# A change to a kernel

A Trainium2 kernel in Tile for eight cores. Each change is traced through the code before it is run; then its result is given, and at the end why.

## The inputs

From the reference program:

~~~python
D_MODEL = 1024
BATCH = 1
SEQ = 1024
DEPTH = 2
GRID_W = 64
CTX_LEN = 256
N_MIXERS = 2
MIXER_MLA = 0
MIXER_CONV = 1
N_HEADS = 8
QK_NOPE = 128
QK_ROPE = 64
V_HEAD = 128
Q_LORA = 256
KV_LORA = 128
CONV_W = 3
D_FF = ((8 * D_MODEL + 3 * 256 - 1) // (3 * 256)) * 256
ROPE_THETA = 10000.0
NORM_EPS = 1e-6
Q_BLOCK = 128
ATTN_SCALE = 1.0 / math.sqrt(QK_NOPE + QK_ROPE)
N_MLA_LAYERS = (DEPTH + N_MIXERS - 1) // N_MIXERS
N_CONV_LAYERS = DEPTH // N_MIXERS
kernel_name = "hybrid_mla_shortconv_dit_block"
_drawn_inputs = setup_float32
def setup_float32(seed: int = 0) -> dict:
    key = jax.random.key(0)
    ks = jax.random.split(key, 24)
    f32 = jnp.float32
    def nrm(k, shape, scale):
        return jax.random.normal(k, shape, f32) * scale
    def gain(k, shape):
        return 1.0 + 0.02 * jax.random.normal(k, shape, f32)
    d = D_MODEL
    return {
        "x": nrm(ks[0], (BATCH, SEQ, d), 1.0),
        "c": nrm(ks[1], (BATCH, d), 1.0),
        "ctx": nrm(ks[2], (BATCH, CTX_LEN, d), 1.0),
        "c_ctx": nrm(ks[3], (d,), 1.0),
        "ada_w": nrm(ks[4], (DEPTH, d, 6 * d), 0.5 * d ** -0.5),
        "ada_b": nrm(ks[5], (DEPTH, 6 * d), 0.02),
        "norm_mix": gain(ks[6], (DEPTH, d)),
        "norm_ffn": gain(ks[7], (DEPTH, d)),
        "mla_w_dq": nrm(ks[8], (N_MLA_LAYERS, d, Q_LORA), d ** -0.5),
        "mla_q_norm": gain(ks[9], (N_MLA_LAYERS, Q_LORA)),
        "mla_w_uq": nrm(ks[10], (N_MLA_LAYERS, Q_LORA, N_HEADS * (QK_NOPE + QK_ROPE)), Q_LORA ** -0.5),
        "mla_w_dkv": nrm(ks[11], (N_MLA_LAYERS, d, KV_LORA + QK_ROPE), d ** -0.5),
        "mla_kv_norm": gain(ks[12], (N_MLA_LAYERS, KV_LORA)),
        "mla_w_ukv": nrm(ks[13], (N_MLA_LAYERS, KV_LORA, N_HEADS * (QK_NOPE + V_HEAD)), KV_LORA ** -0.5),
        "mla_w_o": nrm(ks[14], (N_MLA_LAYERS, N_HEADS * V_HEAD, d), (N_HEADS * V_HEAD) ** -0.5),
        "conv_w_in": nrm(ks[15], (N_CONV_LAYERS, d, 3 * d), d ** -0.5),
        "conv_w": nrm(ks[16], (N_CONV_LAYERS, CONV_W, d), CONV_W ** -0.5),
        "conv_w_out": nrm(ks[17], (N_CONV_LAYERS, d, d), d ** -0.5),
        "ffn_w_gate": nrm(ks[18], (DEPTH, d, D_FF), d ** -0.5),
        "ffn_w_up": nrm(ks[19], (DEPTH, d, D_FF), d ** -0.5),
        "ffn_w_down": nrm(ks[20], (DEPTH, D_FF, d), D_FF ** -0.5),
        "final_norm": gain(ks[21], (d,)),
    }
def setup_float32(seed=0):
    import zlib
    import numpy as np
    out = dict(_drawn_inputs(seed))
    spreads = {}
    factors = {'ctx': 6.91,
     'norm_mix': 4.946,
     'norm_ffn': 6.331,
     'mla_q_norm': 8.0,
     'mla_kv_norm': 8.0,
     'final_norm': 2.752}
    for name, (base, spread) in spreads.items():
        noise = np.random.default_rng([zlib.crc32(name.encode()), seed]).standard_normal(out[name].shape)
        drawn = base * np.exp(spread * noise) if base else spread * noise
        out[name] = __import__('jax').numpy.asarray(drawn.astype(out[name].dtype))
    for name, factor in factors.items():
        out[name] = (out[name] * factor).astype(out[name].dtype)
    return out
def setup_inputs():
    return {k: jnp.asarray(v).astype(jnp.bfloat16) for k, v in setup_float32(0).items()}
~~~

## The kernel

This version passes the check below. Parts that the changes do not touch are left out, as marked.

~~~python
import math
import numpy as np
from concourse import bass, mybir
from concourse.masks import make_identity
from concourse.replica_groups import (
    PhysicalAddress,
    get_dma_mask_from_physical,
    logical_to_physical_core_id,
)
A8 = ("core_a", "core_b", "hbm")
DT = mybir.dt
F32, BF, HF = DT.float32, DT.bfloat16, DT.float16
ALU = mybir.AluOpType
AF = mybir.ActivationFunctionType
AX = mybir.AxisListType
PSUM = bass.MemoryType.PSUM
D, T, C, H, FF = 1024, 128, 32, 8, 2816
TC = T + C
NKEY = 8 * TC
SCALE = 1.0 / math.sqrt(192.0)
EPS = 1e-6
GROUPS = [list(range(8))]
def input_shard_spec():
    return {
        "x": (None, A8, None),
        "ctx": (None, A8, None),
        "c": (None, A8),
        "c_ctx": (A8,),
        "ada_w": (None, A8, None),
        "ffn_w_gate": (None, None, "hbm"),
        "ffn_w_up": (None, None, "hbm"),
        "ffn_w_down": (None, "hbm", None),
    }
def rope_tables():
    n = np.arange(1024)
    freqs = (10000.0 ** (-np.arange(16, dtype=np.float64) / 16)).astype(np.float32)
    row = (n // 64).astype(np.float32)[:, None] * freqs
    col = (n % 64).astype(np.float32)[:, None] * freqs
    cos = np.concatenate([np.cos(row), np.cos(row), np.cos(col), np.cos(col)], 1).T
    sin = np.concatenate([-np.sin(row), np.sin(row), -np.sin(col), np.sin(col)], 1).T
# ... lines 41 to 49 left out
def kernel(tc, ins, outs):
# ... lines 51 to 54 left out
    SYNC = mybir.DependencyInfo(mybir.DependencyClass.Sync, mybir.DependencyReason.DATA)
    def after(dma, other):
        tc.add_manual_dep(dma.ins, other.ins.name, SYNC, reason="order of DMA queue")
    with ExitStack() as es:
        es.enter_context(tc.manual_schedule(engines=None))
        const = es.enter_context(tc.sbuf_pool(name="const", bufs=1))
        acts = es.enter_context(tc.sbuf_pool(name="acts", bufs=1))
        wk = es.enter_context(tc.sbuf_pool(name="wk", bufs=2))
        wk1 = es.enter_context(tc.sbuf_pool(name="wk1", bufs=1))
        ws = es.enter_context(tc.sbuf_pool(name="ws", bufs=9))
        es2 = es.enter_context(ExitStack())
        early = es2.enter_context(tc.sbuf_pool(name="early", bufs=1))
        cc2 = const.tile([128, 2], BF, name="cc2")
        aw0 = early.tile([128, 2048], BF, name="aw0")
        xrow = early.tile([128, 1024], BF, name="xrow")
        crow = early.tile([32, 1024], BF, name="crow")
        prmA = early.tile([96, 128], BF, name="prmA")
        prmB = early.tile([67, 128], BF, name="prmB")
        wdkv = early.tile([128, 8, 192], BF, name="wdkv")
        tab = early.tile([128, 448], HF, name="tab")
        wdq = early.tile([128, 8, 256], BF, name="wdq")
        wuq = early.tile([128, 2, 1536], BF, name="wuq")
        wukv = early.tile([128, 2048], BF, name="wukv")
# ... lines 78 to 88 left out
        ev0 = early.tile([128, 9, 32], F32, name="ev0")
        ev1 = acts.tile([128, 8, 32], F32, name="ev1")
        kvall = acts.tile([128, 2, 8, TC], HF, name="kvall")
# ... lines 92 to 95 left out
        idn = const.tile([128, 128], BF, name="idn")
        make_identity(nc, idn[:])
        ones = const.tile([128, 128], BF, name="ones")
        nc.vector.memset(ones[:], 1.0)
        avg = {n: const.tile([128, 128], BF, name=f"avg{n}") for n in (128, 256, D)}
        zeros = const.tile([128, 512], BF, name="zeros")
        nc.vector.memset(zeros[:], 0.0)
        eps = const.tile([128, 1], F32, name="eps")
        nc.vector.memset(eps[:], EPS)
        idh = const.tile([128, 128], HF, name="idh")
        nc.vector.tensor_copy(out=idh[:], in_=idn[:])
        for n in avg:
            nc.vector.memset(avg[n][:], 1.0 / n)
        ssx = early.tile([128, 4], F32, name="ssx")
        nc.vector.memset(ssx[:], 1.0)
# ... lines 111 to 118 left out
        colA = const.tile([128, 96], F32, name="colA")
        colB = const.tile([128, 67], F32, name="colB")
        mod0 = const.tile([128, 16, 2], F32, name="mod0")
        mod1 = const.tile([128, 80], F32, name="mod1")
# ... lines 123 to 125 left out
        cvd = const.tile([128, 24, 128], BF, name="cvd")
        loads = []
        def chunk(src, nk, ncol):
            t = ws.tile([128, 4096], BF, name="wst", tag="wst")
            v = t[:, 0 : nk * ncol].rearrange("p (k n) -> p k n", k=nk)
            d = nc.sync.dma_start(out=v, in_=src)
            if len(loads) >= 3:
                after(d, loads[-3])
            loads.append(d)
            return v
        def rstd_of(ms, width):
            lnv = wk.tile([128, 160], F32, name="lnv", tag="lnv")
            nc.scalar.activation(lnv[:, 0:width], ms, AF.Ln, bias=eps[:])
            r = wk.tile([128, 160], F32, name="rstd", tag="rstd")
            nc.scalar.activation(r[:, 0:width], lnv[:, 0:width], AF.Exp, scale=-0.5)
            return r[:, 0:width]
        GRP = ((0, 4), (4, 6), (6, 8))
        GRP4 = ((0, 4), (4, 6), (6, 7), (7, 8))
        sq = wk1.tile([128, 8, T], BF, name="sq")
        xab = wk1.tile([128, 8, 130], BF, name="xab")
        def update(x_out, x_in, y, a, b, gate, A, B):
            if a == 0 and A is not None:
                nc.vector.tensor_copy(out=xab[:, :, 128], in_=B)
            for n in range(a, b):
                nc.vector.scalar_tensor_tensor(
                    out=x_out[:, n, :], in0=y(n), scalar=gate[:, n : n + 1], in1=x_in[:, n, :], op0=ALU.mult, op1=ALU.add
                )
            if a == 0 and A is not None:
                for n in range(0, b, 2):
                    nc.gpsimd.tensor_scalar(
                        out=xab[:, n, 0:128], in0=x_out[:, n, :], scalar1=A[:, n : n + 1], scalar2=None, op0=ALU.mult
                    )
            for n in range(a, b, 2):
                if a == 0 and A is not None:
                    nc.scalar.activation(
                        xab[:, n + 1, 0:128], x_out[:, n + 1, :], AF.Identity, scale=A[:, n + 1 : n + 2]
                    )
                m = min(n + 2, b)
                nc.scalar.activation(sq[:, n:m, :], x_out[:, n:m, :], AF.Square)
            if a > 0 and A is not None:
                for n in range(a, b):
                    nc.vector.tensor_scalar(
                        out=xab[:, n, 0:128], in0=x_out[:, n, :], scalar1=A[:, n : n + 1], scalar2=None, op0=ALU.mult
                    )
        FAST = (1, 0, 3, 2, 4, 5, 6, 7)
        def normed(dst, x, A, B, ws_, ps_):
            ss = bank(5)
            def sums(ks):
                for k in ks:
                    nc.tensor.matmul(ss[:, 0:T], lhsT=avg[D][:], rhs=sq[:, k, :], start=k == 0, stop=k == 7)
            for i, k in enumerate(FAST):
                for w_, p_ in zip(ws_, ps_):
# ... lines 178 to 184 left out
                if i == 3:
                    sums(range(4, 8))
            r = rstd_of(ss[:, 0:T], T)
            xr = wk1.tile([128, 8, T], F32, name="xr", tag="xr")
            for k in range(8):
                nc.vector.scalar_tensor_tensor(
                    out=xr[:, k, :], in0=x[:, k, :], scalar=A[:, k : k + 1], in1=r, op0=ALU.mult, op1=ALU.mult
                )
                nc.scalar.activation(dst[:, k, :], xr[:, k, :], AF.Identity, bias=B[:, k : k + 1])
            return r
        def unscaled(p_, r, tag):
            v = p_[:, 0:387].rearrange("p (j t) -> p j t", t=129)
            t = wk1.tile([128, 3, T], F32, name=tag, tag=tag)
            b_ = wk1.tile([128, 3], F32, name=tag + "b", tag=tag + "b")
            nc.vector.tensor_tensor(
                out=t[:], in0=v[:, :, 0:128], in1=r.unsqueeze(1).to_broadcast([128, 3, T]), op=ALU.mult
            )
            nc.vector.tensor_copy(out=b_[:], in_=v[:, :, 128])
            return t, b_
        fresh = []
        def opened(i):
            p_ = bank(i)
            fresh.append(p_)
            return p_
        def first(p_):
            for n, f in enumerate(fresh):
                if f is p_:
                    del fresh[n]
                    return True
            return False
        def first_tiles(outs_, src):
            for k in range(8):
                for p_, c_, w_, j in outs_:
                    nc.tensor.matmul(
                        tilecol(p_, c_), lhsT=w_[:, k, j * 128 : j * 128 + 128], rhs=src[:, k, :],
                        start=first(p_), stop=k == 7, skip_group_check=True,
                    )
        def tilecol(p_, j):
            return p_[:, j * 128 : j * 128 + 128]
        xc = acts.tile([128, 8, T], BF, name="xc")
        xA = acts.tile([128, 8, T], F32, name="xA")
        qabs = acts.tile([128, 8, T], HF, name="qabs")
        qr2 = acts.tile([128, 8, T], HF, name="qr2")
        ckvk = acts.tile([128, 10, 128], HF, name="ckvk")
        oT = acts.tile([128, 8, 128], HF, name="oT")
        qsc = const.tile([128, 2], F32, name="qsc")
        ps = es.enter_context(tc.tile_pool(name="ps", bufs=1, space=PSUM))
        def bank(i, dt=F32):
            return ps.tile(
                [128, 2048 // mybir.dt.size(dt)], dt, name=f"b{i}", tag=f"b{i}_{mybir.dt.size(dt)}", offset=i * 2048
            )
        def busy(n, i, w=512):
            p_ = bank(i)
            for _ in range(n):
                nc.tensor.matmul(p_[:, 0:w], lhsT=ones[:], rhs=zeros[:, 0:w], start=True, stop=True)
        if True:
            ce = early.tile([128, 2], F32, name="ce")
            nc.scalar.activation(ce[:], cc2[:], AF.Exp, scale=-1.0)
            nc.vector.tensor_scalar(out=ce[:], in0=ce[:], scalar1=1.0, scalar2=None, op0=ALU.add)
            cr = early.tile([128, 2], F32, name="cr")
            nc.vector.reciprocal(out=cr[:], in_=ce[:])
            cs = early.tile([128, 2], F32, name="cs")
            nc.vector.tensor_tensor(out=cs[:], in0=cc2[:], in1=cr[:], op=ALU.mult)
            c4 = const.tile([128, 2, 2], BF, name="c4")
            nc.vector.tensor_copy(out=c4[:, :, 0], in_=cs[:])
# ... lines 250 to 258 left out
            snd0 = early.tile([128, 32], F32, name="snd0")
# ... lines 260 to 278 left out
            sqj = early.tile([128, 512], BF, name="sqj")
            sqv = early.tile([128, 512], BF, name="sqv")
            lnx = early.tile([128, 2], F32, name="lnx")
            rx = early.tile([128, 2], F32, name="rx")
            xs = early.tile([128, 1024], HF, name="xs")
            cs_ = early.tile([32, 1024], HF, name="cs_")
            def squares_a(row, n_, c_):
                nc.scalar.activation(sqj[0:n_, :], row[:, 0:512], AF.Square, accum_out=ssx[0:n_, c_ : c_ + 1])
            def squares_v(row, n_, c_):
                nc.vector.scalar_tensor_tensor(
                    out=sqv[0:n_, :], in0=row[:, 512:1024], scalar=1.0, in1=row[:, 512:1024], op0=ALU.mult, op1=ALU.mult,
                    accum_out=ssx[0:n_, c_ + 2 : c_ + 3],
                )
            def total(n_, c_):
                nc.vector.tensor_tensor(
                    out=ssx[0:n_, c_ : c_ + 1], in0=ssx[0:n_, c_ : c_ + 1], in1=ssx[0:n_, c_ + 2 : c_ + 3], op=ALU.add
                )
            def rows_rstd(n_, c_):
                o_ = lnx[0:n_, c_ : c_ + 1]
                nc.scalar.activation(o_, ssx[0:n_, c_ : c_ + 1], AF.Ln, bias=eps[0:n_, :], scale=1.0 / D)
                nc.scalar.activation(rx[0:n_, c_ : c_ + 1], o_, AF.Exp, scale=-0.5)
            squares_a(xrow, 128, 1)
            squares_v(xrow, 128, 1)
# ... lines 302 to 312 left out
            nc.gpsimd.tensor_scalar(
                out=ev0[:, 8, 16:32], in0=ev0[:, 8, 16:32], scalar1=1.0, scalar2=None, op0=ALU.add
            )
            px = bank(7, BF)
# ... lines 317 to 319 left out
            for o_ in (384, 0):
                n_ = 640 if o_ else 384
                nc.vector.tensor_scalar(
                    out=xs[:, o_ : o_ + n_], in0=xrow[:, o_ : o_ + n_], scalar1=rx[:, 1:2], scalar2=None, op0=ALU.mult
                )
            XR = [bank(0, HF), bank(1, HF)]
            for k in (3, 4, 5, 6, 7, 0, 1, 2):
                nc.tensor.transpose(XR[k > 2][:, k * 128 : k * 128 + 128], xs[:, k * 128 : k * 128 + 128], idh[:])
            nc.scalar.activation(cs_[:], crow[:], AF.Identity, scale=rx[0:32, 0:1])
            XRc = bank(2, HF)
            for k in range(8):
                nc.tensor.transpose(XRc[:, k * 32 : k * 32 + 32], cs_[:, k * 128 : k * 128 + 128], idh[0:32, 0:32])
# ... lines 332 to 338 left out
            A0 = early.tile([128, 8, 2], F32, name="A0")
            nc.vector.tensor_tensor(
                out=A0[:], in0=mod0[:, 8:16, :], in1=nmix[0].unsqueeze(2).to_broadcast([128, 8, 2]), op=ALU.mult
            )
            h0 = early.tile([128, 8, TC], HF, name="h0")
            xcr = early.tile([128, 8, 32], F32, name="xcr")
            def h0_tile(k):
                src = XR[k > 2][:, k * 128 : k * 128 + 128]
                if k < 3:
                    nc.vector.tensor_scalar(
                        out=h0[:, k, 0:T], in0=src, scalar1=A0[:, k, 0:1], scalar2=mod0[:, k, 0:1],
                        op0=ALU.mult, op1=ALU.add,
                    )
                else:
                    nc.scalar.activation(h0[:, k, 0:T], src, AF.Identity, bias=mod0[:, k, 0:1], scale=A0[:, k, 0:1])
            for k in (3, 4, 0, 5, 1, 6, 2, 7):
                h0_tile(k)
            nc.vector.tensor_tensor(
                out=xcr[:], in0=XRc, in1=A0[:, :, 1:2].to_broadcast([128, 8, 32]), op=ALU.mult
            )
            nc.vector.tensor_tensor(
                out=h0[:, :, T:TC], in0=xcr[:], in1=mod0[:, 0:8, 1:2].to_broadcast([128, 8, 32]), op=ALU.add
            )
            wkr = early.tile([128, 8, 2, 128], BF, name="wkr")
# ... lines 363 to 371 left out
                    nc.vector.tensor_copy(out=dst[:, :, :, b, :], in_=src[:, :, :, 1 - b, :])
            nc.vector.tensor_copy(out=colB[:, 16:67], in_=pt[:, 16:67])
            pk = [bank(3 + i, F32)[:, 0:160] for i in range(3)]
            KO = (3, 4, 0, 5, 1, 6, 2, 7)
            pq_ = opened(2)
            pq = pq_[:, 0:256].rearrange("p (j t) -> p j t", j=2)
            def q_latent(ks):
                for k in ks:
                    for j in range(2):
                        nc.tensor.matmul(
                            pq[:, j, :], lhsT=wdq[:, k, j * 128 : j * 128 + 128], rhs=h0[:, k, 0:T],
                            start=first(pq_), stop=k == KO[7], skip_group_check=True,
                        )
            for i, k in enumerate(KO):
                nc.tensor.matmul(pk[0], lhsT=wdkv[:, k, 0:128], rhs=h0[:, k, :], start=i == 0, stop=i == 7)
            sqk = wk.tile([128, 160], BF, name="sqk", tag="sqk")
            nc.scalar.activation(sqk[:], pk[0], AF.Square)
            ssk = bank(6, F32)
            for k in range(8):
                nc.tensor.matmul(pk[1], lhsT=wkr[:, k, 0, :], rhs=h0[:, k, :], start=k == 0, stop=k == 7)
                if k == 6:
                    nc.tensor.matmul(ssk[:, 0:TC], lhsT=avg[128][:], rhs=sqk[:], start=True, stop=True)
            for k in range(8):
                nc.tensor.matmul(pk[2], lhsT=wkr[:, k, 1, :], rhs=h0[:, k, :], start=k == 0, stop=k == 7)
            q_latent(KO)
            wukT = early.tile([128, 8, 128], BF, name="wukT")
            pw = bank(1, BF)
            for h in range(8):
                nc.tensor.transpose(pw[:, h * 128 : h * 128 + 128], wukv[:, h * 256 : h * 256 + 128], idn[:])
            rk = rstd_of(ssk[:, 0:TC], TC)
            nc.scalar.copy(out=wukT[:, 0:4, :].rearrange("p h n -> p (h n)"), in_=pw[:, 0:512])
            kvs = early.tile([128, 2, TC], HF, name="kvs")
            t1 = wk.tile([128, 160], F32, name="t1", tag="t1")
            nc.vector.tensor_tensor(out=t1[:], in0=pk[1], in1=tab[:, 0:160], op=ALU.mult)
            t2 = wk.tile([128, 160], F32, name="t2", tag="t2")
            nc.vector.tensor_tensor(out=t2[:], in0=pk[2], in1=tab[:, 160:320], op=ALU.mult)
            nc.vector.scalar_tensor_tensor(
                out=kvs[:, 0, :], in0=pk[0], scalar=kvw, in1=rk, op0=ALU.mult, op1=ALU.mult
            )
            gate1 = nc.vector.tensor_tensor(out=kvs[:, 1, :], in0=t1[:], in1=t2[:], op=ALU.add)
            qa = early.tile([128, 2, 128], HF, name="qa")
            for j in range(2):
                nc.vector.tensor_scalar(
                    out=qa[:, j, :], in0=pq[:, j, :], scalar1=qnw[:, j : j + 1], scalar2=None, op0=ALU.mult
                )
            inc = cc.remote_dma_broadcast_einops(
                kvall[:], kvs[:], remote_sem=cc.sems[1], repeat="R p a f -> S p a R f"
            )
            cc.wait_inc(cc.sems[1], inc, acquire=[kvall[:]])
            aw1 = []
            for a_, b_, n_ in ((0, 2048, 4096), (1, 0, 4096), (1, 4096, 2048)):
                aw1.append(chunk(ins["ada_w"][a_, :, b_ : b_ + n_].unsqueeze(1), 1, n_))
            after(loads[0], gate1)
            wor = ins["mla_w_o"][0].rearrange("(k p) n -> p k n", p=128)
            wo = [chunk(wor[:, j * 4 : j * 4 + 4, :], 4, 1024) for j in range(2)]
            wqr = early.tile([128, 2, 8, 128], BF, name="wqr")
            wuq_h = wuq[:].rearrange("p k (h n) -> p k h n", h=8)
            for g in range(2):
                hs = slice(g * 4, g * 4 + 4)
                eng = nc.gpsimd if g else nc.vector
                for k in range(2):
                    eng.tensor_copy(out=wqr[:, k, hs, 0:64], in_=wuq_h[:, k, hs, 128:192])
                    src = wuq_h[:, k, hs, 128:192].rearrange("p h (g b e) -> p h g b e", g=2, b=2)
                    dst = wqr[:, k, hs, 64:128].rearrange("p h (g b e) -> p h g b e", g=2, b=2)
                    for b in range(2):
                        eng.tensor_copy(out=dst[:, :, :, b, :], in_=src[:, :, :, 1 - b, :])
            for i in range(24):
                nc.gpsimd.tensor_scalar(
                    out=cvd[:, i, :], in0=idn[:], scalar1=cvw[:, i : i + 1], scalar2=None, op0=ALU.mult
                )
            fdg = const.tile([128, 8, 128], BF, name="fdg")
            for i in range(8):
                nc.gpsimd.tensor_scalar(
                    out=fdg[:, i, :], in0=idn[:], scalar1=fnw[:, i : i + 1], scalar2=None, op0=ALU.mult
                )
            qn = [wk.tile([128, 512], HF, name="qn", tag="qn") for _ in range(2)]
            def q_nope(g, p_):
                for i in range(4):
                    h = g * 4 + i
                    for j in range(2):
                        nc.tensor.matmul(
                            p_[:, i * 128 : i * 128 + 128], lhsT=wuq[:, j, h * 192 : h * 192 + 128], rhs=qa[:, j, :],
                            start=j == 0, stop=j == 1,
                        )
                nc.scalar.copy(out=qn[g][:], in_=p_[:])
            def q_rope(g, p_):
                for i in range(4):
                    for j in range(2):
                        nc.tensor.matmul(
                            p_[:, i * 128 : i * 128 + 128], lhsT=wqr[:, j, g * 4 + i, :], rhs=qa[:, j, :],
                            start=j == 0, stop=j == 1,
                        )
                nc.vector.tensor_tensor(
                    out=qr2[:, g * 4 : g * 4 + 4, :],
                    in0=p_[:].rearrange("p (i t) -> p i t", i=4),
                    in1=tab[:, 320:448].unsqueeze(1).to_broadcast([128, 4, 128]),
                    op=ALU.mult,
                )
            def q_absorb(g, p_):
                for i in range(4):
                    nc.tensor.matmul(
                        p_[:, i * 128 : i * 128 + 128], lhsT=wukT[:, g * 4 + i, :], rhs=qn[g][:, i * 128 : i * 128 + 128],
                        start=True, stop=True,
                    )
                nc.scalar.copy(out=qabs[:, g * 4 : g * 4 + 4, :].rearrange("p i t -> p (i t)"), in_=p_[:])
            q_nope(0, bank(4))
            q_rope(0, bank(5))
            q_absorb(0, bank(6))
            nc.scalar.copy(out=wukT[:, 4:8, :].rearrange("p h n -> p (h n)"), in_=pw[:, 512:1024])
            sqq = wk.tile([128, 2, 128], BF, name="sqq", tag="sqq")
            nc.scalar.activation(sqq[:], pq, AF.Square)
            q_nope(1, bank(4))
            q_rope(1, bank(3))
            def q_scale():
                ssq = bank(3, F32)
                for j in range(2):
                    nc.tensor.matmul(ssq[:, 0:1], lhsT=sqq[:, j, :], rhs=avg[256][:, 0:1], start=j == 0, stop=j == 1)
                rq = rstd_of(ssq[:, 0:1], 1)
                nc.vector.tensor_scalar(out=qsc[:, 0:1], in0=rq, scalar1=SCALE, scalar2=None, op0=ALU.mult)
                nc.vector.tensor_scalar(out=qsc[:, 1:2], in0=rq, scalar1=-SCALE, scalar2=None, op0=ALU.mult)
        if True:
            kvT = kvall[:, 0].rearrange("p r t -> p (r t)")
            krT = kvall[:, 1].rearrange("p r t -> p (r t)")
            olq = acts.tile([128, 8, 128], HF, name="olq")
            olT = acts.tile([128, 8, 128], HF, name="olT")
            S, nm, prob, rl, pT, l_, Yb = {}, {}, {}, {}, {}, {}, {}
            def score(h):
                S[h] = ps.tile([128, 1536], F32, name="S", tag=f"S{h % 2}", offset=(h % 2) * 6144)
                for a, n in ((0, 512), (512, 512), (1024, 256)):
                    nc.tensor.matmul(S[h][:, a : a + n], lhsT=qabs[:, h, :], rhs=kvT[:, a : a + n], start=True, stop=False)
                    nc.tensor.matmul(S[h][:, a : a + n], lhsT=qr2[:, h, :], rhs=krT[:, a : a + n], start=False, stop=True)
            def maxi(h):
                mx = wk.tile([128, 1], F32, name="mx", tag="mx")
                nc.vector.tensor_reduce(out=mx[:], in_=S[h][:, 0:NKEY], axis=AX.X, op=ALU.max)
                if h == 0:
                    q_scale()
                nm[h] = wk.tile([128, 1], F32, name="nm", tag="nm")
                nc.vector.tensor_scalar(out=nm[h][:], in0=mx[:], scalar1=qsc[:, 1:2], scalar2=None, op0=ALU.mult)
            def expo(h):
                prob[h] = wk.tile([128, NKEY], HF, name="prob", tag="prob")
                l_[h] = wk.tile([128, 1], F32, name="l", tag="l", bufs=4)
                nc.scalar.activation(
                    prob[h][:], S[h][:, 0:NKEY], AF.Exp, bias=nm[h][:], scale=qsc[:, 0:1], accum_out=l_[h][:]
                )
            def trans(h):
                X = bank(6, HF)
                for i in range(8):
                    nc.tensor.transpose(X[:, i * 128 : i * 128 + 128], prob[h][:, i * 128 : i * 128 + 128], idh[:])
                Yb[h] = bank(7, HF)
                for i in range(2):
                    c0 = 1024 + i * 128
                    nc.tensor.transpose(Yb[h][:, i * 128 : i * 128 + 128], prob[h][:, c0 : c0 + 128], idh[:])
                pT[h] = wk.tile([128, 10, 128], HF, name="pT", tag="pT")
                pf = pT[h][:].rearrange("p a b -> p (a b)")
                nc.vector.tensor_copy(out=pf[:, 0:1024], in_=X[:])
                nc.scalar.copy(out=pf[:, 1024:1280], in_=Yb[h][:, 0:256])
                rl[h] = wk.tile([128, 1], F32, name="rl", tag="rl", bufs=3)
                nc.vector.reciprocal(out=rl[h][:], in_=l_[h][:])
            def pv(h):
                o_ = Yb[h][:, 512:768].bitcast(F32)
                for i in range(10):
                    nc.tensor.matmul(o_, lhsT=pT[h][:, i, :], rhs=ckvk[:, i, :], start=i == 0, stop=i == 9)
                nc.scalar.activation(olq[:, h, :], o_, AF.Identity, scale=rl[h][:])
            def values_a(a, b, pz):
                for h in range(a, b):
                    nc.tensor.transpose(pz[:, (h - a) * 128 : (h - a) * 128 + 128], olq[:, h, :], idh[:])
                nc.vector.tensor_copy(
                    out=olT[:, a:b, :].rearrange("p i t -> p (i t)"), in_=pz[:, 0 : (b - a) * 128]
                )
            def values_b(a, b, po):
                for h in range(a, b):
                    nc.tensor.matmul(
                        po[:, (h - a) * 128 : (h - a) * 128 + 128], lhsT=wukv[:, h * 256 + 128 : h * 256 + 256],
                        rhs=olT[:, h, :], start=True, stop=True,
                    )
                nc.scalar.copy(out=oT[:, a:b, :].rearrange("p i t -> p (i t)"), in_=po[:, 0 : (b - a) * 128])
            score(0)
            nc.scalar.copy(out=xc[:].rearrange("p k t -> p (k t)"), in_=px[:])
            q_absorb(1, bank(5))
            maxi(0)
            ckvk_ps = [(bank(6, HF), 0, 8), (bank(7, HF), 8, 2)]
            for pz, a, n in ckvk_ps:
                for i in range(n):
                    nc.tensor.transpose(pz[:, i * 128 : i * 128 + 128], kvT[:, (a + i) * 128 : (a + i) * 128 + 128], idh[:])
            def ckvk_copy(pz, a, n):
                nc.scalar.copy(out=ckvk[:, a : a + n, :].rearrange("p a b -> p (a b)"), in_=pz[:, 0 : n * 128])
            ckvk_copy(*ckvk_ps[0])
            score(1)
            expo(0)
            ckvk_copy(*ckvk_ps[1])
            snd1 = acts.tile([128, 80], F32, name="snd1")
            def ada2(dst, a, b, o_=0):
                for n in range(a, b):
                    nc.tensor.matmul(
                        dst[:, (n - o_) * 2 : (n - o_) * 2 + 2],
                        lhsT=aw1[n // 32][:, 0, (n % 32) * 128 : (n % 32) * 128 + 128],
                        rhs=c4f[:, 0:2], start=True, stop=True,
                    )
            GI = (0, 0, 0, 0, 1, 1, 2, 2)
            def wo_y(n):
                c0 = (n - GRP[GI[n]][0]) * 128
                return B_[GI[n]][:, c0 : c0 + 128]
            def wo_part(k0, k1, ns):
                for n in ns:
                    for k in range(k0, k1):
                        nc.tensor.matmul(
                            wo_y(n), lhsT=wo[k // 4][:, k % 4, n * 128 : n * 128 + 128],
                            rhs=oT[:, k, :], start=first(B_[GI[n]]), stop=k == 7, skip_group_check=True,
                        )
            A_ = bank(6)
            ada2(A_, 0, 32)
            maxi(1)
            nc.vector.tensor_reduce(
                out=snd1[:, 0:32], in_=A_[:, 0:64].rearrange("p (n b) -> p n b", b=2), axis=AX.X, op=ALU.add
            )
            inc = cc.remote_dma_broadcast_einops(
                ev1[:], snd1[:, 0:32], remote_sem=cc.sems[2], repeat="R p f -> S p R f"
            )
            cc.wait_inc(cc.sems[2], inc, acquire=[ev1[:]])
            for j in range(8):
                if j + 2 < 8:
                    score(j + 2)
                    if j != 5:
                        maxi(j + 2)
                if j < 6:
                    expo(j + 1)
                if j == 6:
                    p2 = bank(1)
                    ada2(p2, 32, 48, 32)
                if j == 7:
                    ada2(p2, 48, 68, 32)
                if j > 0:
                    pv(j - 1)
                if j == 6:
                    values_a(0, 4, bank(0, HF))
                if j == 7:
                    values_b(0, 4, bank(0))
                trans(j)
                if j == 5:
                    maxi(7)
                if j == 6:
                    expo(7)
            B_ = [opened(2)]
            wo_part(0, 4, range(0, 3))
            wo_part(0, 4, range(3, 4))
            B_ += [opened(3), opened(4)]
            values_a(4, 7, bank(0, HF))
            wo_part(0, 4, range(4, 5))
            pv(7)
            values_b(4, 7, bank(0))
            wo_part(0, 4, range(5, 7))
            values_a(7, 8, bank(0, HF))
            wo_part(0, 4, range(7, 8))
            wo_part(4, 7, range(0, 1))
            values_b(7, 8, bank(0))
            wo_part(4, 7, range(1, 5))
            nc.vector.tensor_reduce(out=mod1[:, 0:32], in_=ev1[:].rearrange("p r f -> p f r"), axis=AX.X, op=ALU.add)
            nc.vector.tensor_tensor(out=mod1[:, 0:32], in0=mod1[:, 0:32], in1=colA[:, 16:48], op=ALU.add)
            g1 = [mod1[:, 0:8], mod1[:, 48:56]]
            sh2 = [mod1[:, 8:16], mod1[:, 56:64]]
            g2 = [mod1[:, 24:32], mod1[:, 72:80]]
            sh1_1 = mod1[:, 32:40]
            Affn = const.tile([128, 2, 8], F32, name="Affn")
            Amix = const.tile([128, 8], F32, name="Amix")
            def acol(dst, s, w_):
                nc.vector.scalar_tensor_tensor(out=dst, in0=s, scalar=1.0, in1=w_, op0=ALU.add, op1=ALU.mult)
            acol(Affn[:, 0, :], mod1[:, 16:24], nffn[0])
            for a, b in GRP:
                wo_part(4, 7, range(max(a, 5), b))
                wo_part(7, 8, range(a, b))
                update(xA, xc, wo_y, a, b, g1[0], Affn[:, 0, :], sh2[0])
        es3.close()
        es2.close()
        late = es.enter_context(tc.sbuf_pool(name="late", bufs=1, reuse_waits="tile"))
        def proj(wch, src, a, b, tag):
            y = opened(tag)
            for ks in ((range(4), range(4, 8)) if b - a > 1 else (range(8),)):
                for n in range(a, b):
                    for k in ks:
                        nc.tensor.matmul(
                            tilecol(y, n - a), lhsT=wch[k // 4][:, k % 4, n * 128 : n * 128 + 128], rhs=src[:, k, :],
                            start=first(y), stop=k == 7, skip_group_check=True,
                        )
            return y
        es4 = es.enter_context(ExitStack())
        hP = [late.tile([128, 8, T], BF, name=f"hP{i}") for i in range(2)]
        prt = [late.tile([128, 8, T], BF, name=f"prt{i}") for i in range(2)]
        ebuf = late.tile([128, 10, 16], BF, name="ebuf")
        ev2 = late.tile([128, 8, 48], F32, name="ev2")
        cc = es4.enter_context(
            tc.collective(
                replica_groups=GROUPS,
                shared_outs=[hP[0][:], hP[1][:], prt[0][:], prt[1][:], ebuf[:, 1:9, :], ev2[:]],
                sems=8,
            )
# ... lines 667 to 681 left out
        GN, GS = (3, 4, 4), (0, 3, 7)
        fin = late.tile([128, 8, 1024], BF, name="fin")
        tick = late.tile([1, 8], F32, name="tick")
        def ffn(i, xT, x_out, last, A_next, B_next):
# ... lines 686 to 688 left out
            hT = wk1.tile([128, 8, T], BF, name="hT", tag="hT")
            w, cd = [], []
            def load_w(g):
                cs = slice(GS[g] * 128, (GS[g] + GN[g]) * 128)
                w.append((chunk(wgr[:, :, cs], 8, GN[g] * 128), chunk(wur[:, :, cs], 8, GN[g] * 128)))
            def load_rest(gate=None):
                n_ = len(loads)
                load_w(2)
                if gate is not None:
                    after(loads[n_], gate)
                for g in range(3):
                    cd.append(chunk(wdr[:, g * 4 : min(g * 4 + 4, 11), :], min(4, 11 - g * 4), 1024))
# ... lines 701 to 723 left out
            aT = late.tile([128, 2, 11, T], BF, name="aT", tag="aT")
            tg, bg = unscaled(p0[0], r, "tg")
            tu, bu = unscaled(p0[1], r, "tu")
            sg = wk.tile([128, 512], BF, name="sg", tag="sg")
            for j in range(3):
                nc.scalar.activation(tilecol(sg, j), tg[:, j, :], AF.Silu, bias=bg[:, j : j + 1])
                nc.vector.scalar_tensor_tensor(
                    out=aT[:, 0, j, :], in0=tu[:, j, :], scalar=bu[:, j : j + 1], in1=tilecol(sg, j), op0=ALU.add, op1=ALU.mult
                )
            flip = True
            for g, half in ((1, 0), (0, 1), (1, 1), (2, 1), (2, 0)):
                n = GN[g]
                src = hP[i] if half else hT
                if g == 1 and half == 0:
                    pg, pu = p1
                else:
                    flip = not flip
                    pg, pu = (bank(0), bank(1)) if flip else (bank(6), bank(7))
                    for w_, p_ in zip(w[g], (pg, pu)):
                        for j in range(n):
# ... lines 744 to 751 left out
                sg = wk.tile([128, 512], BF, name="sg", tag="sg")
                nc.scalar.activation(sg[:, 0 : n * 128], pg[:, 0 : n * 128], AF.Silu)
                nc.vector.tensor_tensor(
                    out=aT[:, half, GS[g] : GS[g] + n, :].rearrange("p a b -> p (a b)"),
                    in0=pu[:, 0 : n * 128],
                    in1=sg[:, 0 : n * 128],
                    op=ALU.mult,
                )
            nc.scalar.preload_act_table_set("natural_log_exp_and_others")
# ... lines 761 to 767 left out
            def down(half, n0, n1, tag):
                y = bank(tag)
                for d in range(n0, n1):
                    for k in range(11):
                        nc.tensor.matmul(
                            y[:, (d - n0) * 128 : (d - n0) * 128 + 128],
                            lhsT=cd[k // 4][:, k % 4, d * 128 : d * 128 + 128],
                            rhs=aT[:, half, k, :],
                            start=k == 0,
                            stop=k == 10,
                        )
                return y
            yb = late.tile([128, 8, T], BF, name="yb", tag="yb")
            for p in range(2):
                y = down(1, p * 4, p * 4 + 4, 3 + p)
                yp = yb[:, p * 4 : p * 4 + 4, :].rearrange("p a b -> p (a b)")
                if p:
                    nc.vector.tensor_copy(out=yp, in_=y[:])
                else:
                    nc.scalar.copy(out=yp, in_=y[:])
                to_partner(prt[i][:, p * 4 : p * 4 + 4, :], yb[:, p * 4 : p * 4 + 4, :], sem_p[i * 2 + p])
            for d in range(8):
                nc.vector.scalar_tensor_tensor(
                    out=xT[:, d, :], in0=prt[i][:, d, :], scalar=g2[i][:, d : d + 1], in1=xT[:, d, :],
                    op0=ALU.mult, op1=ALU.add,
                )
            for (a, b), t in zip(GRP4, (2, 3, 4, last)):
# ... lines 795 to 797 left out
        hT = wk1.tile([128, 8, T], BF, name="hT", tag="hT")
        wir = ins["conv_w_in"][0].rearrange("(k p) n -> p k n", p=128)
        pid_v = nc.vector.partition_id()
        z = late.tile([128, 8, 130], BF, name="z")
        nc.vector.memset(ebuf[:, 0, :], 0.0)
        nc.vector.memset(ebuf[:, 9, :], 0.0)
        bt = late.tile([128, 8, 128], BF, name="bt")
        def mm_in(c_, tag):
            p_ = bank(tag)[:].rearrange("p (j t) -> p j t", j=4)
            for j in range(4):
                for k in range(8):
                    nc.tensor.matmul(
                        p_[:, j, :], lhsT=c_[:, k, j * 128 : j * 128 + 128], rhs=hT[:, k, :], start=k == 0, stop=k == 7
                    )
            return p_
# ... lines 813 to 829 left out
        ct = wk1.tile([128, 4, 128], F32, name="ct", tag="ct")
        for j in range(3):
            nc.scalar.activation(ct[:, j, :], tg[:, j, :], AF.Identity, bias=bg[:, j : j + 1])
            nc.vector.scalar_tensor_tensor(
                out=z[:, j, 1:129], in0=tu[:, j, :], scalar=bu[:, j : j + 1], in1=ct[:, j, :], op0=ALU.add, op1=ALU.mult
            )
        nc.scalar.copy(out=ct[:, 3, :], in_=tilecol(q[0], 0))
        nc.vector.tensor_tensor(out=z[:, 3, 1:129], in0=tilecol(q[0], 1), in1=ct[:, 3, :], op=ALU.mult)
        ct = wk1.tile([128, 4, 128], F32, name="ct", tag="ct")
        p_c, p_x = (p_[:].rearrange("p (j t) -> p j t", j=4) for p_ in q[1:])
        nc.scalar.copy(out=ct[:], in_=p_c)
        nc.vector.tensor_tensor(out=z[:, 4:8, 1:129], in0=p_x, in1=ct[:], op=ALU.mult)
        esnd = late.tile([128, 2, 8], BF, name="esnd")
        nc.vector.tensor_copy(out=esnd[:, 0, :], in_=z[:, :, 1])
# ... lines 844 to 848 left out
        for g in range(2):
            p_b = mm_in(cb[g], g)
            nc.scalar.copy(out=bt[:, g * 4 : g * 4 + 4, :], in_=p_b)
        gate2 = nc.vector.tensor_copy(
            out=z[:, :, 0:1], in_=ebuf[:, bass.ds(pid_v, 1), 8:16].rearrange("p o k -> p k o")
# ... lines 854 to 857 left out
        uT = late.tile([128, 8, 128], BF, name="uT")
        for g in range(2):
# ... lines 860 to 869 left out
            nc.vector.tensor_tensor(
                out=uT[:, g * 4 : g * 4 + 4, :], in0=p_u, in1=bt[:, g * 4 : g * 4 + 4, :], op=ALU.mult
            )
        for (a, b), t in zip(GRP4, (2, 3, 4, 0)):
# ... lines 874 to 876 left out
        xfin = late.tile([128, 8, T], BF, name="xfin")
        ffn(1, xA, xfin, 7, None, None)
        after(loads[n_loads + 2], gate2)
        es4.close()
        ysb = late.tile([128, 1024], BF, name="ysb")
        pieces = ((0, 2), (2, 4), (4, 6), (6, 8))
        cc = es.enter_context(tc.collective(replica_groups=GROUPS, shared_outs=[fin[:]], sems=len(pieces)))
        OB = [bank(i) for i in (0, 1, 6, 2)]
        ss = bank(5)
        def rows(k):
            nc.tensor.matmul(tilecol(OB[k // 2], k % 2), lhsT=xfin[:, k, :], rhs=fdg[:, k, :], start=True, stop=True)
        def sums(ks):
            for k in ks:
                nc.tensor.matmul(ss[:, 0:1], lhsT=sq[:, k, :], rhs=avg[D][:, 0:1], start=k == 0, stop=k == 7)
        for k in range(6):
            rows(k)
# ... lines 893 to 895 left out
        sums(range(6, 8))
        r = rstd_of(ss[:, 0:1], 1)
        for p_, (a, b) in enumerate(pieces):
            src = OB[p_][:, 0:256]
            dst = ysb[:, a * 128 : b * 128]
            if p_ % 2:
                nc.scalar.activation(dst, src, AF.Identity, scale=r)
            else:
                nc.vector.tensor_scalar(out=dst, in0=src, scalar1=r, scalar2=None, op0=ALU.mult)
        outr = out[0].rearrange("(r p) f -> p r f", p=128)
        nc.sync.dma_start(out=outr[:, 0, :], in_=ysb[:])
        for sends in ((0, 1, 2, 3),):
            for arm in tc.SwitchCoreId([mybir.EngineType.Pool], n=512):
                rank = arm.logical % 8
                def phys_of(r_):
                    return logical_to_physical_core_id(arm.logical - rank + r_, arm.node_id_4, trn_type="TRN2")
                def mask(r_):
                    return get_dma_mask_from_physical(phys_of(r_), phys_of(0))
# ... lines 914 to 916 left out
                for p_ in sends:
                    cols = slice(pieces[p_][0] * 128, pieces[p_][1] * 128)
                    if rank:
# ... lines 920 to 922 left out
                        )
                    else:
                        cc.wait_inc(
                            cc.sems[p_], sum(bin(mask(r_)).count("1") for r_ in range(1, 8)), acquire=[fin[:, :, cols]]
# ... lines 927 to 930 left out
~~~

## The check

Each version is built for the chip and then run in the instruction-level simulator with its race detector on. The run must end, and the outputs must be finite and agree with the reference within bounds. A version can fail by a data race, a semaphore race, a deadlock, NaN or inf, wrong values, a read of memory that it has not written, or a refusal by the build. The simulator fills memory that was never written with NaN and refuses most reads of bytes that still belong to an earlier tile. Tile gives a tile its slot at its first write; tiles of one tag take their slots in the order in which the code first writes them, while other ready work may be reordered; a deadlock over slots is found when the kernel is built.

## Change 1, to the kernel above

~~~diff
--- before.py
+++ after.py
@@ -474,21 +474,23 @@
                         start=True, stop=True,
                     )
                 nc.scalar.copy(out=qabs[:, g * 4 : g * 4 + 4, :].rearrange("p i t -> p (i t)"), in_=p_[:])
-            q_nope(0, bank(4))
-            q_rope(0, bank(5))
-            q_absorb(0, bank(6))
-            nc.scalar.copy(out=wukT[:, 4:8, :].rearrange("p h n -> p (h n)"), in_=pw[:, 512:1024])
             sqq = wk.tile([128, 2, 128], BF, name="sqq", tag="sqq")
             nc.scalar.activation(sqq[:], pq, AF.Square)
+            q_nope(0, bank(4))
+            nc.scalar.copy(out=wukT[:, 4:8, :].rearrange("p h n -> p (h n)"), in_=pw[:, 512:1024])
+            q_rope(0, bank(5))
+            ssq = bank(0, F32)
+            for j in range(2):
+                nc.tensor.matmul(ssq[:, 0:1], lhsT=sqq[:, j, :], rhs=avg[256][:, 0:1], start=j == 0, stop=j == 1)
+            lq = wk.tile([128, 1], F32, name="lq", tag="lq")
+            nc.scalar.activation(lq[:], ssq[:, 0:1], AF.Ln, bias=eps[:])
+            q_absorb(0, bank(6))
+            rq = wk.tile([128, 1], F32, name="rq", tag="rq")
+            nc.scalar.activation(rq[:], lq[:], AF.Exp, scale=-0.5)
             q_nope(1, bank(4))
             q_rope(1, bank(3))
-            def q_scale():
-                ssq = bank(3, F32)
-                for j in range(2):
-                    nc.tensor.matmul(ssq[:, 0:1], lhsT=sqq[:, j, :], rhs=avg[256][:, 0:1], start=j == 0, stop=j == 1)
-                rq = rstd_of(ssq[:, 0:1], 1)
-                nc.vector.tensor_scalar(out=qsc[:, 0:1], in0=rq, scalar1=SCALE, scalar2=None, op0=ALU.mult)
-                nc.vector.tensor_scalar(out=qsc[:, 1:2], in0=rq, scalar1=-SCALE, scalar2=None, op0=ALU.mult)
+            nc.vector.tensor_scalar(out=qsc[:, 0:1], in0=rq[:], scalar1=SCALE, scalar2=None, op0=ALU.mult)
+            nc.vector.tensor_scalar(out=qsc[:, 1:2], in0=rq[:], scalar1=-SCALE, scalar2=None, op0=ALU.mult)
         if True:
             kvT = kvall[:, 0].rearrange("p r t -> p (r t)")
             krT = kvall[:, 1].rearrange("p r t -> p (r t)")
@@ -503,8 +505,6 @@
             def maxi(h):
                 mx = wk.tile([128, 1], F32, name="mx", tag="mx")
                 nc.vector.tensor_reduce(out=mx[:], in_=S[h][:, 0:NKEY], axis=AX.X, op=ALU.max)
-                if h == 0:
-                    q_scale()
                 nm[h] = wk.tile([128, 1], F32, name="nm", tag="nm")
                 nc.vector.tensor_scalar(out=nm[h][:], in0=mx[:], scalar1=qsc[:, 1:2], scalar2=None, op0=ALU.mult)
             def expo(h):
@@ -523,8 +523,12 @@
                     nc.tensor.transpose(Yb[h][:, i * 128 : i * 128 + 128], prob[h][:, c0 : c0 + 128], idh[:])
                 pT[h] = wk.tile([128, 10, 128], HF, name="pT", tag="pT")
                 pf = pT[h][:].rearrange("p a b -> p (a b)")
-                nc.vector.tensor_copy(out=pf[:, 0:1024], in_=X[:])
-                nc.scalar.copy(out=pf[:, 1024:1280], in_=Yb[h][:, 0:256])
+                if h == 0:
+                    nc.scalar.copy(out=pf[:, 0:1024], in_=X[:])
+                    nc.vector.tensor_copy(out=pf[:, 1024:1280], in_=Yb[h][:, 0:256])
+                else:
+                    nc.vector.tensor_copy(out=pf[:, 0:1024], in_=X[:])
+                    nc.scalar.copy(out=pf[:, 1024:1280], in_=Yb[h][:, 0:256])
                 rl[h] = wk.tile([128, 1], F32, name="rl", tag="rl", bufs=3)
                 nc.vector.reciprocal(out=rl[h][:], in_=l_[h][:])
             def pv(h):
@@ -547,18 +551,21 @@
                 nc.scalar.copy(out=oT[:, a:b, :].rearrange("p i t -> p (i t)"), in_=po[:, 0 : (b - a) * 128])
             score(0)
             nc.scalar.copy(out=xc[:].rearrange("p k t -> p (k t)"), in_=px[:])
-            q_absorb(1, bank(5))
+            q_absorb(1, bank(7))
             maxi(0)
-            ckvk_ps = [(bank(6, HF), 0, 8), (bank(7, HF), 8, 2)]
-            for pz, a, n in ckvk_ps:
+            def ckvk_trans(pz, a, n):
                 for i in range(n):
                     nc.tensor.transpose(pz[:, i * 128 : i * 128 + 128], kvT[:, (a + i) * 128 : (a + i) * 128 + 128], idh[:])
             def ckvk_copy(pz, a, n):
                 nc.scalar.copy(out=ckvk[:, a : a + n, :].rearrange("p a b -> p (a b)"), in_=pz[:, 0 : n * 128])
-            ckvk_copy(*ckvk_ps[0])
+            ckvk_ps = (bank(6, HF), 0, 8)
+            ckvk_trans(*ckvk_ps)
+            ckvk_copy(*ckvk_ps)
             score(1)
+            ckvk_ps = (bank(7, HF), 8, 2)
+            ckvk_trans(*ckvk_ps)
             expo(0)
-            ckvk_copy(*ckvk_ps[1])
+            ckvk_copy(*ckvk_ps)
             snd1 = acts.tile([128, 80], F32, name="snd1")
             def ada2(dst, a, b, o_=0):
                 for n in range(a, b):
~~~

### Trace

1. Hunks in the diff's order.
 - Hunk 1: `sqq` moves ahead of `q_nope(0, bank(4))`; the `wukT[:, 4:8, :]` copy moves ahead of `q_rope(0, bank(5))`. `q_scale` is dissolved: `ssq` goes from bank 3 to `bank(0, F32)`, `rstd_of` is replaced by new `wk` tags `lq` and `rq` (each [128,1] F32), and both `qsc` writes follow `q_rope(1, bank(3))`.
 - Hunk 2: `maxi(0)` loses its call of `q_scale()`.
 - Hunk 3: in `trans`, for h == 0 the two copies of X (bank 6) and Yb (bank 7) swap engines.
 - Hunk 4: `q_absorb(1, ...)` goes from bank 5 to bank 7. The `ckvk` transposes become two calls: bank 6 before `score(1)`, bank 7 after it.

2. `sqq` early. `nc.scalar.activation(sqq[:], pq, AF.Square)` reads bank 2, columns 0 to 255. These are written by `q_latent(KO)`, which runs k over all eight values with j = 0 and 1, and the group ends at `stop=k == KO[7]`. That call stands before the `wukT` transposes, well ahead of the new place. The other reader of `pq` is the VectorE write of `qa`. Could two engines read bank 2 at once? The Trainium skill's page on PSUM says that even two reads collide in one bank and quadrant; Tile's bank tracker serialises two engines on the same bank within a tensor, and `pq` is one tensor. The step leaves nothing open for `sqq`.

3. The `wukT` copy. It reads `pw[:, 512:1024]` in bank 1, filled by eight transposes h = 0..7, of which h = 4..7 make this half. It writes `wukT[:, 4:8, :]`. `q_absorb(0, bank(6))` reads `wukT[:, 0..3, :]`, written earlier by the first half's copy. `q_absorb(1, ...)` reads 4..7 and comes later. Moving it earlier on ScalarE makes it wait only for PE work that was traced before it.

4. `ssq` in bank 0. Who held bank 0? The printed earlier tile is `XR = [bank(0, HF), bank(1, HF)]`: `XR[k > 2]` takes k = 0, 1, 2 in bank 0, and its readers are `h0_tile(0)`, `h0_tile(1)` and `h0_tile(2)` on VectorE. The `h0` they write feeds the `pk` and `q_latent` matmuls, so those reads are upstream of `sqq` itself, because `pq` is made from `h0`. The `ssq` matmuls read `sqq`, hence follow them by data as well as by the release of the tile. The next holder is S[0] at offset 0, 6144 bytes, banks 0 to 2. Its first matmul must wait for the release of `ssq`, whose last reader is the `lq` Ln.

5. Does that wait close a cycle? ScalarE order is: `sqq`, `qn[0]` copy, `wukT` copy, `lq`, `qabs[0:4]` copy, `rq`, `qn[1]` copy, `xc` copy. PE order is: q_nope(0), q_rope(0), two `ssq` matmuls, q_absorb(0), q_nope(1), q_rope(1), score(0). `lq` waits for the `ssq` matmuls, which wait for `sqq`, first of the list. q_absorb(0) waits for `qn[0]`, ahead of `lq`. The reuse of bank 4 by q_nope(1) waits for the `qn[0]` copy. score(0) waits for `lq`, for the `wukT` copy (bank 1), for `sqq` and `qa` (bank 2), and for the `qabs` copy. Every edge points back, so no circle forms.

6. Arithmetic of the scale. For j = 0 and 1, `lhsT=sqq[:, j, :]` is [128,128] and `rhs=avg[256][:, 0:1]` is [128,1] holding 1/256, so `ssq[:, 0:1]` is a mean over 256 latents per token. `start=j == 0` opens and `stop=j == 1` closes the group; no other group is open in bank 0. `AF.Ln` with `bias=eps[:]`, then `AF.Exp` with `scale=-0.5`, repeats `rstd_of` exactly. `lq[:]` is written by Ln before Exp reads it, `rq[:]` by Exp before both `tensor_scalar` lines. All operands are legal: ScalarE reads fp32 PSUM, VectorE reads fp32 SBUF.

7. Pools. `lq` and `rq` are allocated once each in `wk` with bufs=2, so four slots at 32 bytes padded, 128 bytes per partition. Growth is small and the total cannot be formed, since tiles are left out. Removing one use of tags `lnv` and `rstd` shifts which slot later calls take; the remaining calls keep their order, and a slot is reused only after its earlier readers are released.

8. `maxi(0)` without `q_scale`. `qsc[:, 1:2]` is read in `nm[h]` and `qsc[:, 0:1]` in `expo`. Both columns are written by VectorE before `score(0)` is traced. Is the same-engine read safe? The Trainium skill states that a VectorE read-after-write needs a semaphore wait despite the DRAIN; Tile tracks `qsc` as an ordinary tile and emits it. VectorE also waits for `rq`, which depends only on the chain of step 5.

9. `q_absorb(1, bank(7))`. Bank 7 was `px`, a BF tile of 1024 columns, 2048 bytes, a whole bank. Its printed reader is `nc.scalar.copy(out=xc[:]..., in_=px[:])`, one line above the call. Would the matmuls overwrite `px` first? The new F32 tile has tag b7_4 at the same offset, and its first write must wait for the overlapping tile's release, after the `xc` copy. That copy on ScalarE precedes the `qabs[:, 4:8, :]` copy that consumes the result, so PE waits on ScalarE and then ScalarE on PE, in order. `px` has no later printed use. `lhsT=wukT[:, 4 + i, :]` is covered by step 3 and `qn[1]` by q_nope(1).

10. Banks 3 to 5 for `score(1)`. S[1] takes offset 6144 to 12287. Last holders are q_rope(1) in bank 3 (read by the `qr2` multiply), q_nope(1) in bank 4 (read by the `qn[1]` copy) and q_rope(0) in bank 5 (read by the `qr2` multiply). All readers are traced before `score(0)`. score(1) reads `qabs[:, 1, :]` from the first half.

11. `ckvk`. First tuple (bank 6, a=0, n=8): transposes of columns 0..1023 of `kvT` into 1024 HF columns, copied to `ckvk[:, 0:8]`. Bank 6 was q_absorb(0)'s, read by the `qabs[0:4]` copy, earlier. Second tuple (bank 7, a=8, n=2): columns 1024..1279 into 256 columns, after the `qabs[4:8]` copy has released bank 7. The name `ckvk_ps` is rebound, but the first tuple is already consumed. ScalarE then runs expo(0) before the second copy; expo(0) needs S[0], `nm[0]` and `qsc`, all independent of the bank 7 transposes. All ten slices of `ckvk` are written before `pv(0)`.

12. Engine swap at h = 0. X is 1024 HF columns of bank 6, copied by ScalarE to `pf[:, 0:1024]`; VectorE copies `Yb[0][:, 0:256]` to `pf[:, 1024:1280]`. Outputs are HF in SBUF, so the PSUM write rule does not arise. At j = 0 ScalarE runs expo(1) before this copy; expo(1) waits for score(1) and `maxi(1)`, both traced earlier. At j = 1 trans(1) needs bank 6 released by the ScalarE copy, and pv(0) writes `Yb[0][:, 512:768]` only after VectorE has left bank 7, because Tile's bank tracker serialises the two engines on the same bank within the tile `Yb[0]`. At j = 2 and at j = 7 the old branch applies, and score(2) still waits only for expo(0) and `maxi(0)`.

13. Weighing. No fault was found in order, values, slots or operands. The riskiest new access is the q_absorb(1) write over `px` in bank 7; it is closed by the `xc` copy one line earlier and the release of `px`. The next is `ssq` in bank 0, closed by the `h0` data chain before it and the `lq` read ahead of S[0]. The forecast is a pass, with a remainder for bank users in the lines left out.

Verdict before the run: it passes the check (chance of passing: 90 in 100).

### Result

The version passed the check.

## Why change 1 passed

A near version deadlocked:

~~~text
concourse.bass_interp.DeadlockException: Deadlock detected!
Tile b7_473 (needed by I-474, InstMatmult from kernel.py::484) is waiting for a slot of tag 'b7_4' of pool 'ps' (bufs=1); live tiles on the bytes of that tag's free slots: b7_254.
Tile wst_1085 (needed by I-1086, InstDMACopy from kernel.py::131) is waiting for a slot of tag 'wst' (without tag= or offset=, a tile's tag is its name) of pool 'ws' (bufs=9); all of that tag's slots are held by wst_1077, wst_1079, wst_1081, wst_1083, wst_392, wst_394, wst_396, wst_398, wst_400.
If the tiles on a line above must be live at the same time, raise bufs= for their tag or give some of them another tag.
[cut]
~~~

From that version to this one:

~~~diff
--- before.py
+++ after.py
@@ -480,13 +480,16 @@
             nc.scalar.copy(out=wukT[:, 4:8, :].rearrange("p h n -> p (h n)"), in_=pw[:, 512:1024])
             q_rope(0, bank(5))
-            ssq = bank(7, F32)
+            ssq = bank(0, F32)
             for j in range(2):
                 nc.tensor.matmul(ssq[:, 0:1], lhsT=sqq[:, j, :], rhs=avg[256][:, 0:1], start=j == 0, stop=j == 1)
+            lq = wk.tile([128, 1], F32, name="lq", tag="lq")
+            nc.scalar.activation(lq[:], ssq[:, 0:1], AF.Ln, bias=eps[:])
             q_absorb(0, bank(6))
+            rq = wk.tile([128, 1], F32, name="rq", tag="rq")
+            nc.scalar.activation(rq[:], lq[:], AF.Exp, scale=-0.5)
             q_nope(1, bank(4))
             q_rope(1, bank(3))
-            rq = rstd_of(ssq[:, 0:1], 1)
-            nc.vector.tensor_scalar(out=qsc[:, 0:1], in0=rq, scalar1=SCALE, scalar2=None, op0=ALU.mult)
-            nc.vector.tensor_scalar(out=qsc[:, 1:2], in0=rq, scalar1=-SCALE, scalar2=None, op0=ALU.mult)
+            nc.vector.tensor_scalar(out=qsc[:, 0:1], in0=rq[:], scalar1=SCALE, scalar2=None, op0=ALU.mult)
+            nc.vector.tensor_scalar(out=qsc[:, 1:2], in0=rq[:], scalar1=-SCALE, scalar2=None, op0=ALU.mult)
         if True:
             kvT = kvall[:, 0].rearrange("p r t -> p (r t)")
~~~

The easiest place to break was the bank that `ssq` takes. In the near version it was `bank(7, F32)`, traced while `px = bank(7, BF)` was still live: the last printed reader of `px` is `nc.scalar.copy(out=xc[:]..., in_=px[:])`, which comes after `score(0)`. The message shows it: tile b7_473, tag `b7_4`, needed by an `InstMatmult`, waits while b7_254 is live on those bytes. By the hunk's line numbers, kernel.py::484 in the near version is the `ssq` matmul; b7_254 is `px`, the one bank 7 tile printed ahead of it, whose read in the `xc` copy is still to come.

The order in the code made this a circle. The `ssq` matmuls stand ahead of `score(0)` and the `xc` copy, and that copy stands behind ScalarE work which needs later PE results, such as the `qn[1]` copy after `q_nope(1, bank(4))`. The second message line, on `wst`, is probably downstream.

The version here uses `ssq = bank(0, F32)`. The printed earlier holder, `XR[0]`, is last read by `h0_tile`, upstream of `pq` and `sqq`, and `lq` reads `ssq` before `score(0)` needs banks 0 to 2. Bank 7 is next taken by `q_absorb(1, bank(7))`, traced after the `xc` copy. The rule, that a tile waits for its slot while another tile is live on those bytes, comes from the message.

The trace in hindsight. Steps 4, 5 and 9 decided it: bank 0's old readers lie upstream, `lq` frees it ahead of S[0], and the `xc` copy frees bank 7 ahead of `q_absorb(1, bank(7))`.

Step 13 ranks `q_absorb(1)` over `px` first and `ssq` "next"; in this version only the first turns on `px`, while in the near version `ssq` did too, and that run failed at the `ssq` matmul.

Steps 4 and 9 rest on "printed" holders and readers, with lines left out; step 7's total was not formed. The pass settles those doubts for the checker, not for the chip (not run).

To carry over. When a PSUM tile moves to another bank in a hand-ordered kernel, find the last reader of that bank's live tile and check that it is traced before the new tile's first write, not behind work that needs the new tile's engine to go on.
